# A change to a kernel

A Trainium2 kernel in Tile. Each change is traced through the code before it is run; then its result is given, and at the end why.

## The inputs

From the reference program:

~~~python
D_MODEL = 1024
BATCH = 1
SEQ = 2048
DEPTH = 1
MIX_WIDTH = D_MODEL
CONV_WIDTH = MIX_WIDTH // 2
SGU_WIDTH = MIX_WIDTH - CONV_WIDTH
HEAD_DIM = 64
CONV_HEADS = CONV_WIDTH // HEAD_DIM
SGU_HEADS = SGU_WIDTH // HEAD_DIM
CONV_K = 3
CHUNK = 128
IN_COLS = 3 * CONV_WIDTH + 2 * SGU_WIDTH
D_FF = ((8 * D_MODEL // 3 + 255) // 256) * 256
N_MOD = 6
EPS = 1e-6
kernel_name = "hybrid_shortconv_chunked_sgu_adaln"
_first_inputs = setup_inputs
_narrow_inputs = setup_inputs
_drawn_inputs = setup_inputs
def setup_inputs(seed: int = 0) -> dict:
    key = jax.random.key(seed)
    ks = jax.random.split(key, 20)
    f32 = jnp.float32
    nrm = lambda k, shape, scale: jax.random.normal(k, shape, f32) * scale
    gain = lambda k, shape: 1.0 + 0.02 * jax.random.normal(k, shape, f32)
    return {
        "x": nrm(ks[0], (BATCH, SEQ, D_MODEL), 1.0),
        "c": nrm(ks[1], (BATCH, D_MODEL), 1.0),
        "w_mod": nrm(ks[2], (DEPTH, D_MODEL, N_MOD * D_MODEL), D_MODEL ** -0.5),
        "b_mod": nrm(ks[3], (DEPTH, N_MOD * D_MODEL), 0.01),
        "norm_mix": gain(ks[4], (DEPTH, D_MODEL)),
        "w_in": nrm(ks[5], (DEPTH, D_MODEL, IN_COLS), D_MODEL ** -0.5),
        "conv_w": nrm(ks[6], (DEPTH, CONV_K, CONV_WIDTH), CONV_K ** -0.5),
        "v_norm": gain(ks[7], (DEPTH, SGU_WIDTH)),
        "w_s": nrm(ks[8], (DEPTH, SGU_HEADS, CHUNK, CHUNK), CHUNK ** -0.5),
        "b_s": gain(ks[9], (DEPTH, SGU_HEADS, CHUNK)),
        "out_norm_a": gain(ks[10], (DEPTH, CONV_WIDTH)),
        "out_norm_b": gain(ks[11], (DEPTH, SGU_WIDTH)),
        "w_out": nrm(ks[12], (DEPTH, MIX_WIDTH, D_MODEL), MIX_WIDTH ** -0.5),
        "norm_ffn": gain(ks[13], (DEPTH, D_MODEL)),
        "w_up": nrm(ks[14], (DEPTH, D_MODEL, 2 * D_FF), D_MODEL ** -0.5),
        "w_down": nrm(ks[15], (DEPTH, D_FF, D_MODEL), D_FF ** -0.5),
        "norm_final": gain(ks[16], (D_MODEL,)),
    }
def setup_inputs(seed=0):
    import zlib
    import numpy as np
    out = dict(_first_inputs(seed))
    spreads = {}
    factors = {'b_mod': 3.433,
     'norm_mix': 3.884,
     'v_norm': 8.0,
     'b_s': 8.0,
     'out_norm_a': 7.032,
     'out_norm_b': 7.067,
     'norm_ffn': 4.388,
     'norm_final': 2.906}
    for name, (base, spread) in spreads.items():
        noise = np.random.default_rng([zlib.crc32(name.encode()), seed]).standard_normal(out[name].shape)
        drawn = base * np.exp(spread * noise) if base else spread * noise
        out[name] = __import__('jax').numpy.asarray(drawn.astype(out[name].dtype))
    for name, factor in factors.items():
        out[name] = (out[name] * factor).astype(out[name].dtype)
    return out
def setup_inputs(seed=0):
    out = dict(_narrow_inputs(seed))
    wider = {'v_norm': 6.12, 'b_s': 4.27, 'out_norm_a': 3.33, 'out_norm_b': 3.36, 'norm_final': 3.24}
    for name, times in wider.items():
        mean = out[name].mean()
        out[name] = (mean + times * (out[name] - mean)).astype(out[name].dtype)
    return out
def setup_inputs(seed=0):
    import zlib
    import numpy as np
    out = dict(_drawn_inputs(seed))
    spreads = {}
    factors = {}
    for name, (base, spread) in spreads.items():
        noise = np.random.default_rng([zlib.crc32(name.encode()), seed]).standard_normal(out[name].shape)
        drawn = base * np.exp(spread * noise) if base else spread * noise
        out[name] = __import__('jax').numpy.asarray(drawn.astype(out[name].dtype))
    for name, factor in factors.items():
        out[name] = (out[name] * factor).astype(out[name].dtype)
    return out
~~~

## The kernel

This version passes the check below.

~~~python
from contextlib import ExitStack
import concourse.bass as bass
import concourse.tile as tile
from concourse import mybir
from concourse.masks import make_identity
from concourse._compat import with_exitstack
F32 = mybir.dt.float32
F32R = mybir.dt.float32r
AF = mybir.ActivationFunctionType
ALU = mybir.AluOpType
P = 128
S = 2048
D = 1024
CW = 512
FF = 2816
HD = 64
NH = 8
Q = 512
NQ = S // Q
NB = 2
QB = NQ // NB
KT = D // P
CT = CW // P
NJ = FF // P
EPS = 1e-6
V_NMIX, V_NFFN, V_NFIN, V_ONA, V_ONB, V_CW, V_BMOD, V_BS = 0, 8, 16, 24, 28, 32, 44, 92
NVEC = 100
U_CONV, U_V, U_U, U_OUT, U_FF = 0, 12, 16, 20, 28
NU = U_FF + 3 * NJ
@with_exitstack
def trunk_kernel(
    ctx: ExitStack,
    tc: tile.TileContext,
    xT: bass.AP,
    crow: bass.AP,
    wpair: bass.AP,
    wmodT: bass.AP,
    vecs: bass.AP,
    vnorm: bass.AP,
    wsT: bass.AP,
    wts: bass.AP,
    outT: bass.AP,
):
    nc = tc.nc
    const = ctx.enter_context(tc.tile_pool(name="const", bufs=1))
    pool = ctx.enter_context(tc.tile_pool(name="pool", bufs=1))
    psum = ctx.enter_context(tc.tile_pool(name="psum", bufs=8, space=bass.MemoryType.PSUM))
    def ps_tile(name):
        return psum.tile([P, Q], F32, tag="ps", name=name)
    def hi_lo_tile(name):
        return pool.tile([P, 2, Q], F32R, tag="hT", name=name, bufs=16)
    def quad(tag, name, bufs, dt=F32):
        return pool.tile([P, 4, Q], dt, tag=tag, name=name, bufs=bufs)
    def tmp(name):
        return pool.tile([P, Q], F32, tag="t", name=name, bufs=6)
    cb = const.tile([P, D], F32, name="cb")
    nc.sync.dma_start(cb, crow.partition_broadcast(P))
    vec = const.tile([P, NVEC], F32, name="vec")
    ones_d = const.tile([P, P], F32, name="ones_d")
    nc.vector.memset(ones_d, 1.0 / D)
    ones_c = const.tile([P, P], F32, name="ones_c")
    nc.vector.memset(ones_c, 1.0 / CW)
    eps_t = const.tile([P, 1], F32, name="eps_t")
    nc.vector.memset(eps_t, EPS)
    ident = const.tile([P, P], F32, name="ident")
    make_identity(nc, ident)
    def vcol(i):
        return vec[:, i:i + 1]
    def refine(r, ms, n):
        y = tmp("nw")[:, :n]
        a = tmp("nw2")[:, :n]
        nc.vector.tensor_mul(y, r, r)
        nc.vector.scalar_tensor_tensor(out=y, in0=ms, scalar=EPS, in1=y, op0=ALU.add, op1=ALU.mult)
        nc.vector.scalar_tensor_tensor(out=a, in0=y, scalar=-10.0 / 3.0, in1=y, op0=ALU.add, op1=ALU.mult)
        nc.vector.tensor_scalar(out=a, in0=a, scalar1=0.375, scalar2=1.875, op0=ALU.mult, op1=ALU.add)
        nc.vector.tensor_mul(r, r, a)
    def square_into(acc, src, first, add=None):
        if first:
            nc.scalar.activation(acc, src, AF.Square)
        else:
            sq = tmp("sq")[:, :src.shape[-1]]
            nc.scalar.activation(sq, src, AF.Square)
            (add or nc.vector).tensor_add(acc, acc, sq)
    def acc_tile(name):
        return pool.tile([P, Q], F32, tag="acc", name=name, bufs=3)
    def rms_rows(sums, ones, name):
        n = sums[0].shape[-1]
        ms = ps_tile(f"ms_{name}")[:, :n]
        for k, s in enumerate(sums):
            nc.tensor.matmul(ms, ones, s, start=k == 0, stop=k == len(sums) - 1)
        return rms_finish(ms, n, name)
    def rms_finish(ms, n, name):
        r = pool.tile([P, Q], F32, tag="R", name=f"R_{name}", bufs=2)[:, :n]
        nc.scalar.activation(r, ms, AF.Abs_reciprocal_sqrt, bias=eps_t)
        refine(r, ms, n)
        return r
    def split(dst, src, sub=None):
        nc.scalar.copy(dst[:, 0, :], src)
        (sub or nc.vector).tensor_sub(dst[:, 1, :], src, dst[:, 0, :].bitcast(F32))
    def weight(u, name, sub=None):
        raw = pool.tile([P, 1024], F32, tag="raw", name=f"raw_{name}", bufs=3)
        nc.sync.dma_start(raw, wts[u])
        w = pool.tile([P, 2, 1024], F32R, tag="w", name=f"w_{name}", bufs=5)
        split(w, raw, sub)
        return w
    def mm3(ps, l_hi, l_lo, r_hi, r_lo, start, stop):
        nc.tensor.matmul(ps, l_hi, r_hi, start=start, stop=False)
        nc.tensor.matmul(ps, l_hi, r_lo, start=False, stop=False)
        nc.tensor.matmul(ps, l_lo, r_hi, start=False, stop=stop)
    mod = const.tile([P, 48], F32, name="mod")
    gain = const.tile([P, 2, KT], F32, name="gain")
    def modulation(t, w):
        nc.vector.scalar_tensor_tensor(
            out=w, in0=w, scalar=1.0, in1=cb, op0=ALU.mult, op1=ALU.mult, accum_out=mod[:, t:t + 1]
        )
        nc.vector.tensor_add(mod[:, t:t + 1], mod[:, t:t + 1], vcol(V_BMOD + t))
    def gains(i, g0, kt):
        nc.vector.scalar_tensor_tensor(
            out=gain[:, i, kt:kt + 1], in0=mod[:, 24 * i + 8 + kt:24 * i + 9 + kt], scalar=1.0,
            in1=vcol(g0 + kt), op0=ALU.add, op1=ALU.mult,
        )
    todo = list(range(16, 48))
    def more_modulation(n):
        for _ in range(min(n, len(todo))):
            t = todo.pop(0)
            raw = pool.tile([P, 1024], F32, tag="raw", name=f"wm_{t}", bufs=3)
            nc.sync.dma_start(raw, wmodT[t - 16])
            modulation(t, raw)
            if 32 <= t < 40:
                gains(1, V_NFFN, t - 32)
    def modulated(src, r, i, kt, name):
        u = tmp(f"u_{name}")
        sh = mod[:, 24 * i + kt:24 * i + kt + 1]
        h = hi_lo_tile(f"h_{name}")
        nc.vector.scalar_tensor_tensor(
            out=u, in0=src, scalar=gain[:, i, kt:kt + 1], in1=r, op0=ALU.mult, op1=ALU.mult
        )
        nc.scalar.activation(h[:, 0, :], u, AF.Identity, bias=sh)
        nc.vector.scalar_tensor_tensor(
            out=h[:, 1, :], in0=u, scalar=sh, in1=h[:, 0, :].bitcast(F32), op0=ALU.add, op1=ALU.subtract
        )
        return h
    def load_x(q):
        xs = []
        for kt in range(KT):
            xt = pool.tile([P, Q], F32, tag="xin", name=f"xin_{q}_{kt}", bufs=8)
            nc.sync.dma_start(xt, xT[q, :, kt, :])
            xs.append(xt)
        return xs
    def x_squares(q, xs, add=None):
        acc = acc_tile(f"sx_{q}")
        for kt in range(KT):
            square_into(acc, xs[kt], kt == 0, add)
        return acc
    halo = const.tile([P, CT, 2], F32, name="halo")
    nc.vector.memset(halo, 0.0)
    ws_sb = const.tile([P, NH, P], F32, name="ws_sb")
    vn_b = const.tile([P, CW], F32, name="vn_b")
    def sgu_consts():
        nc.sync.dma_start(ws_sb, wsT)
        nc.gpsimd.affine_select(
            out=ws_sb, in_=ws_sb, compare_op=ALU.is_ge, fill=0.0, base=0,
            pattern=[[0, NH], [1, P]], channel_multiplier=-1,
        )
        nc.sync.dma_start(vn_b, vnorm.partition_broadcast(P))
    def project(ps, w, hq, kts=range(KT)):
        for kt in kts:
            sl = slice(kt * P, kt * P + P)
            mm3(ps, w[:, 0, sl], w[:, 1, sl], hq[kt][:, 0, :], hq[kt][:, 1, :], kt == 0, kt == KT - 1)
    class Conv:
        def __init__(self, b):
            self.b = b
            self.ya = None
        def gate(self, ct, i, cg, hc, bg):
            b = self.b
            if self.ya is None:
                self.ya = [quad("x1", f"ya_{b}_{k}", 4) for k in range(QB)]
                self.acc = [acc_tile(f"sa_{b}_{k}") for k in range(QB)]
            cgs = tmp(f"cg_{b}_{ct}_{i}")
            nc.scalar.copy(cgs, cg)
            z = pool.tile([P, Q + 2], F32, tag="xin", name=f"z_{b}_{ct}_{i}", bufs=8)
            nc.vector.tensor_copy(z[:, 0:2], halo[:, ct, :])
            nc.vector.tensor_mul(z[:, 2:], hc, cgs)
            nc.vector.tensor_copy(halo[:, ct, :], z[:, Q:Q + 2])
            t = tmp(f"cv_{b}_{ct}_{i}")
            nc.scalar.mul(t, z[:, 0:Q], vcol(V_CW + ct))
            for k in (1, 2):
                nc.vector.scalar_tensor_tensor(
                    out=t, in0=z[:, k:k + Q], scalar=vcol(V_CW + 4 * k + ct), in1=t,
                    op0=ALU.mult, op1=ALU.add,
                )
            y = self.ya[i][:, ct, :]
            nc.vector.tensor_mul(y, bg, t)
            square_into(self.acc[i], y, ct == 0)
        def normalise(self, i):
            r = rms_rows([self.acc[i]], ones_c, f"a{self.b}_{i}")
            for ct in range(CT):
                nc.vector.tensor_mul(self.ya[i][:, ct, :], self.ya[i][:, ct, :], r)
        def split(self, i):
            return [scaled_split(self.ya[i][:, ct, :], vcol(V_ONA + ct), f"ya_{self.b}_{i}_{ct}")
                    for ct in range(CT)]
        def unit(self, u):
            return weight(U_CONV + u, f"c{self.b}_{u}")
        def ps(self, u, i):
            return ps_tile(f"c{self.b}_{u}_{i}")
        def rest(self, u0, pss, hT, extra):
            for u in range(u0, 3 * CT):
                w = self.unit(u)
                row = []
                for i in range(QB):
                    ps = self.ps(u, i)
                    project(ps, w, hT[i])
                    row.append(ps)
                pss.append(row)
                extra()
                if u % 3 == 2:
                    for i in range(QB):
                        self.gate(u // 3, i, *[row[i] for row in pss])
                    pss = []
    def scaled_split(src, col, name):
        h = hi_lo_tile(name)
        nc.scalar.mul(h[:, 0, :], src, col)
        nc.vector.scalar_tensor_tensor(
            out=h[:, 1, :], in0=src, scalar=col, in1=h[:, 0, :].bitcast(F32), op0=ALU.mult, op1=ALU.subtract
        )
        return h
    def token_rms(t, name):
        n = Q // P
        ms = pool.tile([P, n], F32, tag="ms", name=f"ms_{name}", bufs=2)
        for c in range(n):
            sq = tmp(f"sq_{name}")
            nc.scalar.activation(sq, t[:, c, :], AF.Square, accum_out=ms[:, c:c + 1])
        nc.vector.tensor_scalar_mul(ms, ms, 1.0 / CW)
        r = pool.tile([P, n], F32, tag="rt", name=f"rt_{name}", bufs=2)
        nc.scalar.activation(r, ms, AF.Abs_reciprocal_sqrt, bias=eps_t)
        refine(r, ms, n)
        return r
    def token_major(hq, ws, out, name, after=lambda c: None):
        for c in range(Q // P):
            ps = ps_tile(f"{name}_{c}")
            csl = slice(c * P, c * P + P)
            for kt in range(KT):
                h, w = hq[kt], ws[kt // 2]
                ksl = slice((kt % 2) * CW, (kt % 2) * CW + CW)
                mm3(ps, h[:, 0, csl], h[:, 1, csl], w[:, 0, ksl], w[:, 1, ksl], kt == 0, kt == KT - 1)
            nc.scalar.activation(out[:, c, :], ps, AF.Gelu_apprx_tanh)
            after(c)
    def spatial_gate(u, vn, name):
        pss = []
        for hp in range(NH // 2):
            ps = ps_tile(f"mx_{name}_{hp}").rearrange("p (h c d) -> p h c d", h=2, d=HD)
            for k in range(2):
                h = 2 * hp + k
                dsl = slice(h * HD, h * HD + HD)
                nc.tensor.matmul(ps[:, k], ws_sb[:, h, :], vn[:, :, dsl], start=True, stop=True)
            for k in range(2):
                h = 2 * hp + k
                dsl = slice(h * HD, h * HD + HD)
                nc.vector.scalar_tensor_tensor(
                    out=u[:, :, dsl], in0=ps[:, k], scalar=vcol(V_BS + h), in1=u[:, :, dsl],
                    op0=ALU.add, op1=ALU.mult,
                )
        r = token_rms(u, f"y_{name}")
        for c in range(Q // P):
            nc.vector.tensor_scalar_mul(u[:, c, :], u[:, c, :], r[:, c:c + 1])
    def channel_major(y, name):
        out = []
        for ct in range(CT):
            ps = ps_tile(f"tr_{name}_{ct}")
            for c in range(Q // P):
                csl = slice(c * P, c * P + P)
                nc.tensor.transpose(ps[:, csl], y[:, c, ct * P:ct * P + P], ident)
            out.append(scaled_split(ps, vcol(V_ONB + ct), f"yb_{name}_{ct}"))
        return out
    def mixer(b, hT, conv):
        wv = [weight(U_V + k, f"v{b}_{k}") for k in range(4)]
        vn = []
        for i in range(QB):
            v = quad("x1", f"v_{b}_{i}", 4)
            def after(c):
                if i == 0 and c in (1, 2):
                    conv.normalise(c - 1)
                if i == 0:
                    more_modulation(2)
            token_major(hT[i], wv, v, f"v{b}_{i}", after)
            r = token_rms(v, f"v{b}_{i}")
            for c in range(Q // P):
                nc.vector.scalar_tensor_tensor(
                    out=v[:, c, :], in0=v[:, c, :], scalar=r[:, c:c + 1], in1=vn_b, op0=ALU.mult, op1=ALU.mult
                )
            vn.append(v)
        more_modulation(len(todo))
        wu = [weight(U_U + k, f"u{b}_{k}") for k in range(4)]
        us = [quad("g", f"u_{b}_{i}", 3) for i in range(QB)]
        y = []
        token_major(hT[0], wu, us[0], f"u{b}_0")
        spatial_gate(us[0], vn[0], f"{b}_0")
        y.append(conv.split(0))
        def after(c):
            if c == 2:
                y[0] += channel_major(us[0], f"{b}_0")
        token_major(hT[1], wu, us[1], f"u{b}_1", after)
        spatial_gate(us[1], vn[1], f"{b}_1")
        y.append(conv.split(1))
        return y, lambda: channel_major(us[1], f"{b}_1")
    def out_proj(b, y, late):
        xq = [[quad("x1", f"x1_{b}_{i}_{k}", 4) for k in range(2)] for i in range(QB)]
        for k in range(2):
            for i in range(QB):
                nc.sync.dma_start(xq[i][k], xT[b * QB + i, :, 4 * k:4 * k + 4, :])
        x1 = [[xq[i][dt // 4][:, dt % 4, :] for dt in range(KT)] for i in range(QB)]
        acc = [acc_tile(f"s1_{b}_{i}") for i in range(QB)]
        h2 = [[], []]
        for grp in range(2):
            ws = [weight(U_OUT + 4 * grp + k, f"o{b}_{grp}_{k}") for k in range(4)]
            for i in range(QB):
                for k in range(4):
                    dt = 4 * grp + k
                    ps = ps_tile(f"o{b}_{i}_{dt}")
                    project(ps, ws[k], y[i])
                    x = x1[i][dt]
                    nc.vector.scalar_tensor_tensor(
                        out=x, in0=ps, scalar=mod[:, 16 + dt:17 + dt], in1=x, op0=ALU.mult, op1=ALU.add
                    )
                    square_into(acc[i], x, dt == 0)
                    if (grp, i, k) == (0, 0, 1):
                        y[1] += late()
                    if (grp, i) == (1, 1):
                        if k == 0:
                            r = rms_rows([acc[0]], ones_d, f"1{b}_0")
                        for kt in ((), (0, 1, 2), (3, 4, 5), (6, 7))[k]:
                            h2[0].append(modulated(x1[0][kt], r, 1, kt, f"2_{b}_0_{kt}"))
        def second():
            r = rms_rows([acc[1]], ones_d, f"1{b}_1")
            return lambda: [modulated(x1[1][kt], r, 1, kt, f"2_{b}_1_{kt}") for kt in range(KT)]
        return x1, h2, second
    class Up:
        def __init__(self, b, j):
            self.b, self.j = b, j
            self.w = [weight(U_FF + 3 * j + k, f"gu{b}_{j}_{k}") for k in range(2)]
            self.g = quad("g", f"g_{b}_{j}", 3, F32R)
        def run(self, i, h, mid=lambda: None, late=lambda: None):
            pss = []
            for k in range(2):
                ps = ps_tile(f"gu{self.b}_{self.j}_{i}_{k}")
                project(ps, self.w[k], h)
                pss.append(ps)
                if k == 0:
                    mid()
            late()
            s = tmp(f"s_{self.b}_{self.j}_{i}")
            nc.scalar.activation(s, pss[0], AF.Silu)
            nc.vector.tensor_mul(s, pss[1], s)
            split(self.g[:, 2 * i:2 * i + 2, :], s)
    class Down:
        def __init__(self, b, ups, x1):
            self.b, self.ups, self.x1 = b, ups, x1
            self.w = [weight(U_FF + 3 * u.j + 2, f"d{b}_{u.j}") for u in ups]
        def run(self, i, lead=0, after=lambda dt: None, sl=slice(0, Q)):
            n = len(self.ups)
            pss = {}
            def part(dt, k):
                if k == 0:
                    pss[dt] = ps_tile(f"d{self.b}_{self.ups[0].j}_{i}_{dt}")[:, sl]
                dsl = slice(dt * P, dt * P + P)
                w, g = self.w[k], self.ups[k].g
                mm3(pss[dt], w[:, 0, dsl], w[:, 1, dsl], g[:, 2 * i, sl], g[:, 2 * i + 1, sl],
                    k == 0, k == n - 1)
            for dt in range(lead):
                part(dt, 0)
            for dt in range(KT):
                for k in range(1 if dt < lead else 0, n):
                    part(dt, k)
                x = self.x1[i][dt][:, sl]
                nc.vector.scalar_tensor_tensor(
                    out=x, in0=pss[dt], scalar=mod[:, 40 + dt:41 + dt], in1=x, op0=ALU.mult, op1=ALU.add
                )
                after(dt)
    def final(b, i, dt, x1, r, sl=slice(0, Q), eng=None):
        x = x1[i][dt][:, sl]
        nc.vector.scalar_tensor_tensor(
            out=x, in0=x, scalar=vcol(V_NFIN + dt), in1=r, op0=ALU.mult, op1=ALU.mult
        )
        nc.sync.dma_start(outT[b * QB + i, :, dt, sl], x)
    def ffn(b, x1, h2, second, before_last, last):
        ups = [Up(b, 0), Up(b, 1)]
        later = []
        ups[0].run(0, h2[0], mid=lambda: later.append(second()))
        h2[1] = later[0]()
        ups[1].run(0, h2[0])
        ups[0].run(1, h2[1])
        ups[1].run(1, h2[1])
        for j in range(2, NJ, 2):
            nxt = Up(b, j)
            for i in range(QB):
                nxt.run(i, h2[i])
            down = Down(b, ups, x1)
            for i in range(QB):
                down.run(i)
            ups = [nxt, Up(b, j + 1)]
            if j + 2 < NJ:
                for i in range(QB):
                    ups[1].run(i, h2[i])
            if j + 4 == NJ:
                before_last()
        last(ups, Down(b, ups, x1))
    def start():
        ms = [ps_tile(f"ms_x{q}") for q in range(QB)]
        xs = [load_x(0)]
        nc.scalar.activation(cb, cb, AF.Silu)
        nc.sync.dma_start(vec, vecs)
        for kt in range(KT):
            sq = tmp(f"sq0_{kt}")
            nc.scalar.activation(sq, xs[0][kt], AF.Square)
            nc.tensor.matmul(ms[0], ones_d, sq, start=kt == 0, stop=kt == KT - 1)
        conv = Conv(0)
        pss = [[None] * QB for _ in range(4)]
        for i in range(QB):
            for u in range(4):
                pss[u][i] = conv.ps(u, i)
        ws = []
        hT = [[], []]
        r = [rms_finish(ms[0], Q, "x0")]
        for kt in range(KT):
            pair = pool.tile([P, 2, D], F32, tag="x1", name=f"wp_{kt}", bufs=4)
            nc.sync.dma_start(pair, wpair[kt])
            modulation(kt, pair[:, 0, :])
            modulation(8 + kt, pair[:, 1, :])
            gains(0, V_NMIX, kt)
            if kt < 4:
                ws.append(weight(U_CONV + kt, f"c0_{kt}", nc.gpsimd))
            hT[0].append(modulated(xs[0][kt], r[0], 0, kt, f"1_0_{kt}"))
            for u, w in enumerate(ws):
                project(pss[u][0], w, hT[0], range(kt + 1) if u == kt else (kt,))
        xs.append(load_x(1))
        acc = x_squares(1, xs[1], nc.gpsimd)
        nc.tensor.matmul(ms[1], ones_d, acc, start=True, stop=True)
        r.append(rms_finish(ms[1], Q, "x1"))
        for kt in range(KT):
            hT[1].append(modulated(xs[1][kt], r[1], 0, kt, f"1_1_{kt}"))
            for u, w in enumerate(ws):
                project(pss[u][1], w, hT[1], (kt,))
        sgu_consts()
        for i in range(QB):
            conv.gate(0, i, *[pss[u][i] for u in range(3)])
        conv.rest(4, pss[3:], hT, lambda: more_modulation(3))
        return hT, conv
    nxt = {}
    def first_of_next():
        q = QB
        xs = load_x(q)
        acc = x_squares(q, xs)
        nxt["x"] = [xs]
        nxt["r"] = [rms_rows([acc], ones_d, f"x{q}")]
        nxt["h"] = [[], []]
    def transition(ups, down):
        b = 0
        x1 = down.x1
        acc = [acc_tile(f"s2_{b}_{i}") for i in range(QB)]
        ups[1].run(0, nxt["h2"][0])
        def after(dt):
            square_into(acc[0], x1[0][dt], dt == 0)
            nxt["h"][0].append(modulated(nxt["x"][0][dt], nxt["r"][0], 0, dt, f"1_{QB}_{dt}"))
        down.run(0, 4, after)
        def mid():
            r = rms_rows([acc[0]], ones_d, f"f{b}_0")
            nxt["x"].append(load_x(QB + 1))
            for dt in range(KT):
                final(b, 0, dt, x1, r)
            nxt["acc"] = x_squares(QB + 1, nxt["x"][1], nc.gpsimd)
        ups[1].run(1, nxt["h2"][1], mid=mid)
        def after(dt):
            square_into(acc[1], x1[1][dt], dt == 0)
            if dt == 0:
                nxt["r"].append(rms_rows([nxt["acc"]], ones_d, f"x{QB + 1}"))
            nxt["h"][1].append(modulated(nxt["x"][1][dt], nxt["r"][1], 0, dt, f"1_{QB + 1}_{dt}"))
        down.run(1, 4, after)
        conv = Conv(1)
        ws, pss = [], [[None] * QB for _ in range(3)]
        for i in range(QB):
            for u in range(3):
                if i == 0:
                    ws.append(conv.unit(u))
                pss[u][i] = conv.ps(u, i)
                project(pss[u][i], ws[u], nxt["h"][i])
                if (i, u) == (0, 0):
                    r = rms_rows([acc[1]], ones_d, f"f{b}_1")
                    for dt in range(KT):
                        final(b, 1, dt, x1, r)
            conv.gate(0, i, *[row[i] for row in pss])
        conv.rest(3, [], nxt["h"], lambda: None)
        nxt["conv"] = conv
    def ending(ups, down):
        b = NB - 1
        x1 = down.x1
        acc = acc_tile(f"s2_{b}_0")
        ups[1].run(0, nxt["h2"][0])
        down.run(0, 4, lambda dt: square_into(acc, x1[0][dt], dt == 0))
        def mid():
            r = rms_rows([acc], ones_d, f"f{b}_0")
            for dt in range(KT):
                final(b, 0, dt, x1, r)
        ups[1].run(1, nxt["h2"][1], mid=mid)
        n = Q // 2
        acc = acc_tile(f"s2_{b}_1")
        sls = [slice(0, n), slice(n, Q)]
        sums, rs = [[], []], []
        for half, sl in enumerate(sls):
            def after(dt):
                x = x1[1][dt][:, sl]
                if dt == KT - 1:
                    sq = tmp("sq")[:, :n]
                    nc.scalar.activation(sq, x, AF.Square)
                    sums[half] = [acc[:, sl], sq]
                else:
                    square_into(acc[:, sl], x, dt == 0)
                if half == 1:
                    if dt == 0:
                        rs.append(rms_rows(sums[0], ones_d, f"f{b}_1_0"))
                    else:
                        for t in (dt,) if dt < KT - 1 else (dt, 0):
                            final(b, 1, t, x1, rs[0], sls[0], nc.gpsimd)
            down.run(1, 4 if half == 0 else 0, after, sl)
        r = rms_rows(sums[1], ones_d, f"f{b}_1_1")
        for dt in range(KT):
            final(b, 1, dt, x1, r, sls[1], nc.gpsimd if dt % 4 == 3 else None)
    hT, conv = start()
    for b in range(NB):
        y, late = mixer(b, hT, conv)
        x1, h2, second = out_proj(b, y, late)
        nxt["h2"] = h2
        if b + 1 < NB:
            ffn(b, x1, h2, second, first_of_next, transition)
            hT, conv = nxt["h"], nxt["conv"]
        else:
            ffn(b, x1, h2, second, lambda: None, ending)
def _columns(a):
    return a.reshape(-1, P).T
def _k_tiles(w):
    return w.reshape(-1, P, w.shape[1]).transpose(1, 0, 2)
def _layouts(x, c, w_mod, b_mod, norm_mix, w_in, conv_w, v_norm, w_s, b_s,
             out_norm_a, out_norm_b, w_out, norm_ffn, w_up, w_down, norm_final):
    import numpy as np
    units = []
    for ct in range(CT):
        for k in (1, 2, 0):
            o = k * CW + ct * P
            units.append(_k_tiles(w_in[0][:, o:o + P]))
    for o in (2048, 1536):
        for k in range(4):
            units.append(_k_tiles(w_in[0][2 * k * P:(2 * k + 2) * P, o:o + CW]))
    for dt in range(KT):
        units.append(_k_tiles(w_out[0][:, dt * P:dt * P + P]))
    for j in range(NJ):
        units.append(_k_tiles(w_up[0][:, j * P:j * P + P]))
        units.append(_k_tiles(w_up[0][:, FF + j * P:FF + j * P + P]))
        units.append(w_down[0][j * P:j * P + P])
    pairs = w_mod[0].T.reshape(6, KT, P, D)[:2].transpose(1, 2, 0, 3)
    vecs = np.concatenate(
        [_columns(norm_mix[0]), _columns(norm_ffn[0]), _columns(norm_final), _columns(out_norm_a[0]),
         _columns(out_norm_b[0]), _columns(conv_w[0].reshape(-1)), _columns(b_mod[0]), b_s[0].T], axis=1)
    return {
        "xT": x[0].T.reshape(KT, P, NQ, Q).transpose(2, 1, 0, 3),
        "crow": c[0],
        "wpair": pairs,
        "wmodT": w_mod[0].T.reshape(48, P, D)[16:],
        "vecs": vecs,
        "vnorm": v_norm[0],
        "wsT": w_s[0].transpose(2, 0, 1),
        "wts": np.stack([u.reshape(P, 1024) for u in units]),
    }
def kernel(**inputs):
    import numpy as np
    import concourse.bacc as bacc
    from concourse.bass_utils import run_bass_kernel_spmd
    nc = bacc.Bacc("TRN2", target_bir_lowering=False, num_devices=1, dynamic_dma_scratch_size=1024)
    arrays, args = {}, []
    for name, a in _layouts(**{k: np.asarray(v) for k, v in inputs.items()}).items():
        a = np.ascontiguousarray(a)
        arrays[f"in_{name}"] = a
        args.append(nc.dram_tensor(f"in_{name}", a.shape, mybir.dt.from_np(a.dtype), kind="ExternalInput").ap())
    out = nc.dram_tensor("outT", (NQ, P, KT, Q), F32, kind="ExternalOutput").ap()
    with tile.TileContext(nc) as tc:
        trunk_kernel(tc, *args, out)
    r = run_bass_kernel_spmd(nc, [arrays], core_ids=[0])
    got = r.results[0]["outT"]
    return np.ascontiguousarray(got.transpose(0, 3, 2, 1)).reshape(1, S, D)
~~~

## The check

Each version is built for the chip and then run in the instruction-level simulator with its race detector on. The run must end, and the outputs must be finite and agree with the reference within bounds. A version can fail by a data race, a semaphore race, a deadlock, NaN or inf, wrong values, a read of memory that it has not written, or a refusal by the build. The simulator fills memory that was never written with NaN and refuses most reads of bytes that still belong to an earlier tile. Tile gives a tile its slot at its first write; tiles of one tag take their slots in the order in which the code first writes them, while other ready work may be reordered; a deadlock over slots is found when the kernel is built.

## Change 1, to the kernel above

~~~diff
--- before.py
+++ after.py
@@ -23,6 +23,7 @@
 CT = CW // P
 NJ = FF // P
 EPS = 1e-6
+HS = 0.375 ** 0.2
 V_NMIX, V_NFFN, V_NFIN, V_ONA, V_ONB, V_CW, V_BMOD, V_BS = 0, 8, 16, 24, 28, 32, 44, 92
 NVEC = 100
 U_CONV, U_V, U_U, U_OUT, U_FF = 0, 12, 16, 20, 28
@@ -54,26 +55,27 @@
     def tmp(name):
         return pool.tile([P, Q], F32, tag="t", name=name, bufs=6)
     cb = const.tile([P, D], F32, name="cb")
-    nc.sync.dma_start(cb, crow.partition_broadcast(P))
     vec = const.tile([P, NVEC], F32, name="vec")
     ones_d = const.tile([P, P], F32, name="ones_d")
     nc.vector.memset(ones_d, 1.0 / D)
     ones_c = const.tile([P, P], F32, name="ones_c")
     nc.vector.memset(ones_c, 1.0 / CW)
     eps_t = const.tile([P, 1], F32, name="eps_t")
-    nc.vector.memset(eps_t, EPS)
+    nc.vector.memset(eps_t, EPS * HS ** -2)
     ident = const.tile([P, P], F32, name="ident")
     make_identity(nc, ident)
     def vcol(i):
         return vec[:, i:i + 1]
-    def refine(r, ms, n):
-        y = tmp("nw")[:, :n]
-        a = tmp("nw2")[:, :n]
+    def rsqrt_into(r, ms, n):
+        nc.scalar.activation(r, ms, AF.Abs_reciprocal_sqrt, bias=eps_t, scale=HS ** -2)
+        y = tmp("y")[:, :n]
+        a = tmp("a")[:, :n]
         nc.vector.tensor_mul(y, r, r)
         nc.vector.scalar_tensor_tensor(out=y, in0=ms, scalar=EPS, in1=y, op0=ALU.add, op1=ALU.mult)
-        nc.vector.scalar_tensor_tensor(out=a, in0=y, scalar=-10.0 / 3.0, in1=y, op0=ALU.add, op1=ALU.mult)
-        nc.vector.tensor_scalar(out=a, in0=a, scalar1=0.375, scalar2=1.875, op0=ALU.mult, op1=ALU.add)
-        nc.vector.tensor_mul(r, r, a)
+        nc.vector.scalar_tensor_tensor(
+            out=a, in0=y, scalar=-10.0 / 3.0 * HS ** 2, in1=y, op0=ALU.add, op1=ALU.mult
+        )
+        nc.vector.scalar_tensor_tensor(out=r, in0=a, scalar=5.0 * HS ** 4, in1=r, op0=ALU.add, op1=ALU.mult)
     def square_into(acc, src, first, add=None):
         if first:
             nc.scalar.activation(acc, src, AF.Square)
@@ -83,24 +85,25 @@
             (add or nc.vector).tensor_add(acc, acc, sq)
     def acc_tile(name):
         return pool.tile([P, Q], F32, tag="acc", name=name, bufs=3)
-    def rms_rows(sums, ones, name):
+    def rms_rows(sums, ones, name, ms=None):
         n = sums[0].shape[-1]
-        ms = ps_tile(f"ms_{name}")[:, :n]
+        ms = (ms or ps_tile(f"ms_{name}"))[:, :n]
         for k, s in enumerate(sums):
             nc.tensor.matmul(ms, ones, s, start=k == 0, stop=k == len(sums) - 1)
         return rms_finish(ms, n, name)
     def rms_finish(ms, n, name):
         r = pool.tile([P, Q], F32, tag="R", name=f"R_{name}", bufs=2)[:, :n]
-        nc.scalar.activation(r, ms, AF.Abs_reciprocal_sqrt, bias=eps_t)
-        refine(r, ms, n)
+        rsqrt_into(r, ms, n)
         return r
     def split(dst, src, sub=None):
         nc.scalar.copy(dst[:, 0, :], src)
         (sub or nc.vector).tensor_sub(dst[:, 1, :], src, dst[:, 0, :].bitcast(F32))
+    def weight_tile(name):
+        return pool.tile([P, 2, 1024], F32R, tag="w", name=f"w_{name}", bufs=5)
     def weight(u, name, sub=None):
         raw = pool.tile([P, 1024], F32, tag="raw", name=f"raw_{name}", bufs=3)
         nc.sync.dma_start(raw, wts[u])
-        w = pool.tile([P, 2, 1024], F32R, tag="w", name=f"w_{name}", bufs=5)
+        w = weight_tile(name)
         split(w, raw, sub)
         return w
     def mm3(ps, l_hi, l_lo, r_hi, r_lo, start, stop):
@@ -128,25 +131,28 @@
             modulation(t, raw)
             if 32 <= t < 40:
                 gains(1, V_NFFN, t - 32)
-    def modulated(src, r, i, kt, name):
-        u = tmp(f"u_{name}")
+    def scaled(dst, src, r, i, kt):
+        nc.vector.scalar_tensor_tensor(
+            out=dst, in0=src, scalar=gain[:, i, kt:kt + 1], in1=r, op0=ALU.mult, op1=ALU.mult
+        )
+    def shifted(u, i, kt, name):
         sh = mod[:, 24 * i + kt:24 * i + kt + 1]
         h = hi_lo_tile(f"h_{name}")
-        nc.vector.scalar_tensor_tensor(
-            out=u, in0=src, scalar=gain[:, i, kt:kt + 1], in1=r, op0=ALU.mult, op1=ALU.mult
-        )
         nc.scalar.activation(h[:, 0, :], u, AF.Identity, bias=sh)
         nc.vector.scalar_tensor_tensor(
             out=h[:, 1, :], in0=u, scalar=sh, in1=h[:, 0, :].bitcast(F32), op0=ALU.add, op1=ALU.subtract
         )
         return h
+    def modulated(src, r, i, kt, name):
+        u = tmp(f"u_{name}")
+        scaled(u, src, r, i, kt)
+        return shifted(u, i, kt, name)
+    def load_x_tile(q, kt):
+        xt = pool.tile([P, Q], F32, tag="xin", name=f"xin_{q}_{kt}", bufs=8)
+        nc.sync.dma_start(xt, xT[q, :, kt, :])
+        return xt
     def load_x(q):
-        xs = []
-        for kt in range(KT):
-            xt = pool.tile([P, Q], F32, tag="xin", name=f"xin_{q}_{kt}", bufs=8)
-            nc.sync.dma_start(xt, xT[q, :, kt, :])
-            xs.append(xt)
-        return xs
+        return [load_x_tile(q, kt) for kt in range(KT)]
     def x_squares(q, xs, add=None):
         acc = acc_tile(f"sx_{q}")
         for kt in range(KT):
@@ -163,10 +169,10 @@
             pattern=[[0, NH], [1, P]], channel_multiplier=-1,
         )
         nc.sync.dma_start(vn_b, vnorm.partition_broadcast(P))
-    def project(ps, w, hq, kts=range(KT)):
-        for kt in kts:
-            sl = slice(kt * P, kt * P + P)
-            mm3(ps, w[:, 0, sl], w[:, 1, sl], hq[kt][:, 0, :], hq[kt][:, 1, :], kt == 0, kt == KT - 1)
+    def project(ps, w, hq, sl=slice(0, Q)):
+        for kt in range(KT):
+            ksl = slice(kt * P, kt * P + P)
+            mm3(ps, w[:, 0, ksl], w[:, 1, ksl], hq[kt][:, 0, sl], hq[kt][:, 1, sl], kt == 0, kt == KT - 1)
     class Conv:
         def __init__(self, b):
             self.b = b
@@ -199,8 +205,11 @@
         def split(self, i):
             return [scaled_split(self.ya[i][:, ct, :], vcol(V_ONA + ct), f"ya_{self.b}_{i}_{ct}")
                     for ct in range(CT)]
-        def unit(self, u):
-            return weight(U_CONV + u, f"c{self.b}_{u}")
+        def unit(self, u, sub=None):
+            return weight(U_CONV + u, f"c{self.b}_{u}", sub)
+        def first(self, n):
+            m = n - n % 3
+            return [(u, i) for us in (range(m), range(m, n)) for i in range(QB) for u in us]
         def ps(self, u, i):
             return ps_tile(f"c{self.b}_{u}_{i}")
         def rest(self, u0, pss, hT, extra):
@@ -232,8 +241,7 @@
             nc.scalar.activation(sq, t[:, c, :], AF.Square, accum_out=ms[:, c:c + 1])
         nc.vector.tensor_scalar_mul(ms, ms, 1.0 / CW)
         r = pool.tile([P, n], F32, tag="rt", name=f"rt_{name}", bufs=2)
-        nc.scalar.activation(r, ms, AF.Abs_reciprocal_sqrt, bias=eps_t)
-        refine(r, ms, n)
+        rsqrt_into(r, ms, n)
         return r
     def token_major(hq, ws, out, name, after=lambda c: None):
         for c in range(Q // P):
@@ -308,6 +316,7 @@
         for k in range(2):
             for i in range(QB):
                 nc.sync.dma_start(xq[i][k], xT[b * QB + i, :, 4 * k:4 * k + 4, :])
+        nxt["xq"] = xq
         x1 = [[xq[i][dt // 4][:, dt % 4, :] for dt in range(KT)] for i in range(QB)]
         acc = [acc_tile(f"s1_{b}_{i}") for i in range(QB)]
         h2 = [[], []]
@@ -339,19 +348,18 @@
             self.b, self.j = b, j
             self.w = [weight(U_FF + 3 * j + k, f"gu{b}_{j}_{k}") for k in range(2)]
             self.g = quad("g", f"g_{b}_{j}", 3, F32R)
-        def run(self, i, h, mid=lambda: None, late=lambda: None):
+        def run(self, i, h, mid=lambda: None, sl=slice(0, Q)):
             pss = []
             for k in range(2):
-                ps = ps_tile(f"gu{self.b}_{self.j}_{i}_{k}")
-                project(ps, self.w[k], h)
+                ps = ps_tile(f"gu{self.b}_{self.j}_{i}_{k}")[:, sl]
+                project(ps, self.w[k], h, sl=sl)
                 pss.append(ps)
                 if k == 0:
                     mid()
-            late()
-            s = tmp(f"s_{self.b}_{self.j}_{i}")
+            s = tmp(f"s_{self.b}_{self.j}_{i}")[:, sl]
             nc.scalar.activation(s, pss[0], AF.Silu)
             nc.vector.tensor_mul(s, pss[1], s)
-            split(self.g[:, 2 * i:2 * i + 2, :], s)
+            split(self.g[:, 2 * i:2 * i + 2, sl], s)
     class Down:
         def __init__(self, b, ups, x1):
             self.b, self.ups, self.x1 = b, ups, x1
@@ -376,13 +384,14 @@
                     out=x, in0=pss[dt], scalar=mod[:, 40 + dt:41 + dt], in1=x, op0=ALU.mult, op1=ALU.add
                 )
                 after(dt)
-    def final(b, i, dt, x1, r, sl=slice(0, Q), eng=None):
-        x = x1[i][dt][:, sl]
+    def final(x, dt, r):
         nc.vector.scalar_tensor_tensor(
             out=x, in0=x, scalar=vcol(V_NFIN + dt), in1=r, op0=ALU.mult, op1=ALU.mult
         )
-        nc.sync.dma_start(outT[b * QB + i, :, dt, sl], x)
-    def ffn(b, x1, h2, second, before_last, last):
+    def store(b, i, xq, dt, n, sl=slice(0, Q)):
+        d0 = dt + 1 - n
+        nc.sync.dma_start(outT[b * QB + i, :, d0:dt + 1, sl], xq[i][d0 // 4][:, d0 % 4:d0 % 4 + n, sl])
+    def ffn(b, x1, h2, second, early, last):
         ups = [Up(b, 0), Up(b, 1)]
         later = []
         ups[0].run(0, h2[0], mid=lambda: later.append(second()))
@@ -394,6 +403,7 @@
             nxt = Up(b, j)
             for i in range(QB):
                 nxt.run(i, h2[i])
+                early(j, i)
             down = Down(b, ups, x1)
             for i in range(QB):
                 down.run(i)
@@ -401,139 +411,168 @@
             if j + 2 < NJ:
                 for i in range(QB):
                     ups[1].run(i, h2[i])
-            if j + 4 == NJ:
-                before_last()
         last(ups, Down(b, ups, x1))
     def start():
+        n = 4
         ms = [ps_tile(f"ms_x{q}") for q in range(QB)]
-        xs = [load_x(0)]
-        nc.scalar.activation(cb, cb, AF.Silu)
+        conv = Conv(0)
+        pss = [[None] * QB for _ in range(n)]
+        for u, i in conv.first(n):
+            pss[u][i] = conv.ps(u, i)
+        xs = [load_x(0), None]
+        nc.sync.dma_start(cb, crow.partition_broadcast(P))
         nc.sync.dma_start(vec, vecs)
         for kt in range(KT):
             sq = tmp(f"sq0_{kt}")
             nc.scalar.activation(sq, xs[0][kt], AF.Square)
             nc.tensor.matmul(ms[0], ones_d, sq, start=kt == 0, stop=kt == KT - 1)
-        conv = Conv(0)
-        pss = [[None] * QB for _ in range(4)]
-        for i in range(QB):
-            for u in range(4):
-                pss[u][i] = conv.ps(u, i)
-        ws = []
+        nc.scalar.activation(cb, cb, AF.Silu)
         hT = [[], []]
-        r = [rms_finish(ms[0], Q, "x0")]
-        for kt in range(KT):
+        r = [None, None]
+        ws = [weight_tile(f"c0_k{k}") for k in range(KT // 2)]
+        def load(kt):
             pair = pool.tile([P, 2, D], F32, tag="x1", name=f"wp_{kt}", bufs=4)
             nc.sync.dma_start(pair, wpair[kt])
+            raw = pool.tile([P, 1024], F32, tag="raw", name=f"raw_c0_k{kt}", bufs=3)[:, :n * P]
+            nc.sync.dma_start(
+                raw.rearrange("p (u c) -> p u c", u=n),
+                wts[U_CONV:U_CONV + n, :, kt * P:kt * P + P].rearrange("u p c -> p u c"),
+            )
+            if kt == 2:
+                xs[1] = load_x(1)
             modulation(kt, pair[:, 0, :])
             modulation(8 + kt, pair[:, 1, :])
             gains(0, V_NMIX, kt)
-            if kt < 4:
-                ws.append(weight(U_CONV + kt, f"c0_{kt}", nc.gpsimd))
-            hT[0].append(modulated(xs[0][kt], r[0], 0, kt, f"1_0_{kt}"))
-            for u, w in enumerate(ws):
-                project(pss[u][0], w, hT[0], range(kt + 1) if u == kt else (kt,))
-        xs.append(load_x(1))
-        acc = x_squares(1, xs[1], nc.gpsimd)
-        nc.tensor.matmul(ms[1], ones_d, acc, start=True, stop=True)
-        r.append(rms_finish(ms[1], Q, "x1"))
+            split(ws[kt // 2][:, :, (kt % 2) * n * P:(kt % 2 + 1) * n * P], raw, nc.gpsimd)
+        def step(i, kt):
+            hT[i].append(modulated(xs[i][kt], r[i], 0, kt, f"1_{i}_{kt}"))
+            h, w = hT[i][kt], ws[kt // 2]
+            for u in range(n):
+                o = (kt % 2 * n + u) * P
+                mm3(pss[u][i], w[:, 0, o:o + P], w[:, 1, o:o + P], h[:, 0, :], h[:, 1, :],
+                    kt == 0, kt == KT - 1)
         for kt in range(KT):
-            hT[1].append(modulated(xs[1][kt], r[1], 0, kt, f"1_1_{kt}"))
-            for u, w in enumerate(ws):
-                project(pss[u][1], w, hT[1], (kt,))
+            load(kt)
+            if kt == 0:
+                r[0] = rms_finish(ms[0], Q, "x0")
+            step(0, kt)
+            if kt == 3:
+                acc = x_squares(1, xs[1], nc.gpsimd)
+            if kt == 4:
+                nc.tensor.matmul(ms[1], ones_d, acc, start=True, stop=True)
+                r[1] = rms_finish(ms[1], Q, "x1")
+            if kt >= 5:
+                step(1, 2 * (kt - 5))
+                step(1, 2 * (kt - 5) + 1)
+        step(1, 6)
+        step(1, 7)
         sgu_consts()
         for i in range(QB):
             conv.gate(0, i, *[pss[u][i] for u in range(3)])
-        conv.rest(4, pss[3:], hT, lambda: more_modulation(3))
+        conv.rest(n, pss[3:], hT, lambda: more_modulation(3))
         return hT, conv
     nxt = {}
-    def first_of_next():
+    def early(j, i):
         q = QB
-        xs = load_x(q)
-        acc = x_squares(q, xs)
-        nxt["x"] = [xs]
-        nxt["r"] = [rms_rows([acc], ones_d, f"x{q}")]
-        nxt["h"] = [[], []]
+        if j + 6 == NJ and i == 0:
+            xs = load_x(q)
+            nxt["x"] = [xs]
+            nxt["acc"] = x_squares(q, xs)
+        if j + 4 == NJ and i == 0:
+            r = rms_rows([nxt["acc"]], ones_d, f"x{q}")
+            for kt in range(KT):
+                scaled(nxt["x"][0][kt], nxt["x"][0][kt], r, 0, kt)
+            nxt["h"] = [[], []]
     def transition(ups, down):
         b = 0
-        x1 = down.x1
+        x1, xq, h2, h = down.x1, nxt["xq"], nxt["h2"], nxt["h"]
         acc = [acc_tile(f"s2_{b}_{i}") for i in range(QB)]
-        ups[1].run(0, nxt["h2"][0])
+        ups[1].run(0, h2[0])
+        xs = []
         def after(dt):
-            square_into(acc[0], x1[0][dt], dt == 0)
-            nxt["h"][0].append(modulated(nxt["x"][0][dt], nxt["r"][0], 0, dt, f"1_{QB}_{dt}"))
+            square_into(acc[0], x1[0][dt], dt == 0, nc.gpsimd)
+            h[0].append(shifted(nxt["x"][0][dt], 0, dt, f"1_{QB}_{dt}"))
+            xs.append(load_x_tile(QB + 1, dt))
         down.run(0, 4, after)
-        def mid():
-            r = rms_rows([acc[0]], ones_d, f"f{b}_0")
-            nxt["x"].append(load_x(QB + 1))
-            for dt in range(KT):
-                final(b, 0, dt, x1, r)
-            nxt["acc"] = x_squares(QB + 1, nxt["x"][1], nc.gpsimd)
-        ups[1].run(1, nxt["h2"][1], mid=mid)
+        ups[1].run(1, h2[1])
+        sx = x_squares(QB + 1, xs, nc.gpsimd)
+        r0 = rms_rows([acc[0]], ones_d, f"f{b}_0")
+        conv = Conv(1)
+        n = 4
+        ws = [conv.unit(u, nc.gpsimd) for u in range(3)]
+        r3 = []
         def after(dt):
-            square_into(acc[1], x1[1][dt], dt == 0)
-            if dt == 0:
-                nxt["r"].append(rms_rows([nxt["acc"]], ones_d, f"x{QB + 1}"))
-            nxt["h"][1].append(modulated(nxt["x"][1][dt], nxt["r"][1], 0, dt, f"1_{QB + 1}_{dt}"))
+            square_into(acc[1], x1[1][dt], dt == 0, nc.gpsimd)
+            final(x1[0][dt], dt, r0)
+            if dt % 4 == 3:
+                store(b, 0, xq, dt, 4)
+            if dt == 3:
+                r3.append(rms_rows([sx], ones_d, f"x{QB + 1}"))
         down.run(1, 4, after)
-        conv = Conv(1)
-        ws, pss = [], [[None] * QB for _ in range(3)]
+        ws.append(conv.unit(3, nc.gpsimd))
+        pss = [[None] * QB for _ in range(n)]
+        ms = ps_tile(f"ms_f{b}_1")
+        for u, i in conv.first(n):
+            pss[u][i] = conv.ps(u, i)
         for i in range(QB):
-            for u in range(3):
-                if i == 0:
-                    ws.append(conv.unit(u))
-                pss[u][i] = conv.ps(u, i)
-                project(pss[u][i], ws[u], nxt["h"][i])
+            for u in range(n):
+                project(pss[u][i], ws[u], h[i])
                 if (i, u) == (0, 0):
-                    r = rms_rows([acc[1]], ones_d, f"f{b}_1")
+                    for kt in range(KT):
+                        h[1].append(modulated(xs[kt], r3[0], 0, kt, f"1_{QB + 1}_{kt}"))
+                if (i, u) == (0, 2):
+                    r1 = rms_rows([acc[1]], ones_d, f"f{b}_1", ms)
+                    conv.gate(0, 0, *[row[0] for row in pss[:3]])
                     for dt in range(KT):
-                        final(b, 1, dt, x1, r)
-            conv.gate(0, i, *[row[i] for row in pss])
-        conv.rest(3, [], nxt["h"], lambda: None)
+                        final(x1[1][dt], dt, r1)
+                        if dt % 4 == 3:
+                            store(b, 1, xq, dt, 4)
+                if (i, u) == (1, 2):
+                    conv.gate(0, 1, *[row[1] for row in pss[:3]])
+        conv.rest(n, pss[3:], h, lambda: None)
         nxt["conv"] = conv
     def ending(ups, down):
         b = NB - 1
-        x1 = down.x1
-        acc = acc_tile(f"s2_{b}_0")
-        ups[1].run(0, nxt["h2"][0])
-        down.run(0, 4, lambda dt: square_into(acc, x1[0][dt], dt == 0))
-        def mid():
-            r = rms_rows([acc], ones_d, f"f{b}_0")
-            for dt in range(KT):
-                final(b, 0, dt, x1, r)
-        ups[1].run(1, nxt["h2"][1], mid=mid)
+        x1, xq, h2 = down.x1, nxt["xq"], nxt["h2"]
         n = Q // 2
-        acc = acc_tile(f"s2_{b}_1")
-        sls = [slice(0, n), slice(n, Q)]
-        sums, rs = [[], []], []
-        for half, sl in enumerate(sls):
+        pieces = [(0, slice(0, Q)), (1, slice(0, n)), (1, slice(n, Q))]
+        for k, (i, sl) in enumerate(pieces):
+            def mid():
+                if k:
+                    i0, sl0 = pieces[k - 1]
+                    r = rms_rows(sums, ones_d, f"f{b}_{k - 1}")
+                    for dt in range(KT):
+                        final(x1[i0][dt][:, sl0], dt, r)
+                        if dt % 4 == 3:
+                            store(b, i0, xq, dt, 4, sl0)
+            ups[1].run(i, h2[i], mid, sl)
+            acc = acc_tile(f"s2_{b}_{k}")[:, sl]
+            sums = [acc]
             def after(dt):
-                x = x1[1][dt][:, sl]
-                if dt == KT - 1:
-                    sq = tmp("sq")[:, :n]
+                x = x1[i][dt][:, sl]
+                if dt < KT - 2:
+                    square_into(acc, x, dt == 0, nc.gpsimd)
+                else:
+                    sq = tmp("sq")[:, sl]
                     nc.scalar.activation(sq, x, AF.Square)
-                    sums[half] = [acc[:, sl], sq]
-                else:
-                    square_into(acc[:, sl], x, dt == 0)
-                if half == 1:
-                    if dt == 0:
-                        rs.append(rms_rows(sums[0], ones_d, f"f{b}_1_0"))
-                    else:
-                        for t in (dt,) if dt < KT - 1 else (dt, 0):
-                            final(b, 1, t, x1, rs[0], sls[0], nc.gpsimd)
-            down.run(1, 4 if half == 0 else 0, after, sl)
-        r = rms_rows(sums[1], ones_d, f"f{b}_1_1")
+                    sums.append(sq)
+            down.run(i, 4, after, sl)
+        i, sl = pieces[-1]
+        r = rms_rows(sums, ones_d, f"f{b}_2")
         for dt in range(KT):
-            final(b, 1, dt, x1, r, sls[1], nc.gpsimd if dt % 4 == 3 else None)
+            final(x1[i][dt][:, sl], dt, r)
+            if dt % 2:
+                store(b, i, xq, dt, 2, sl)
     hT, conv = start()
     for b in range(NB):
         y, late = mixer(b, hT, conv)
         x1, h2, second = out_proj(b, y, late)
         nxt["h2"] = h2
         if b + 1 < NB:
-            ffn(b, x1, h2, second, first_of_next, transition)
+            ffn(b, x1, h2, second, early, transition)
             hT, conv = nxt["h"], nxt["conv"]
         else:
-            ffn(b, x1, h2, second, lambda: None, ending)
+            ffn(b, x1, h2, second, lambda j, i: None, ending)
 def _columns(a):
     return a.reshape(-1, P).T
 def _k_tiles(w):
~~~

### Trace

1. The hunks, in order.
- `HS = 0.375 ** 0.2`: new constant.
- The DMA into `cb` leaves the top. `eps_t` becomes `EPS * HS ** -2`. `refine` becomes `rsqrt_into`, with two tiles of tag `t` and four VectorE ops.
- `rms_rows` takes an optional PSUM tile `ms`; `weight_tile` is factored out (tag `w`, 5 slots).
- `modulated` splits into `scaled` and `shifted`; `load_x_tile` (tag `xin`, 8 slots).
- `project` loses `kts` and gains a column slice `sl`.
- `Conv.unit` takes `sub`; `Conv.first` gives a PSUM tile order.
- `token_rms` calls `rsqrt_into`.
- `out_proj` stores `nxt["xq"]`.
- `Up.run` gains `sl` and loses `late`.
- `final` and `store` are separated; `ffn` calls `early(j, i)`.
- `start` is rewritten: four `w` tiles by k-pair, `load_x(1)` at `kt == 2`, `x_squares(1, …)` at `kt == 3`, `ms[1]` at `kt == 4`. Tags `xin`, `t`, `x1`, `raw`, `w`, `ps`, `R`, `acc`, `hT`.
- `early`, `transition` and `ending` are rewritten, and the main loop passes `early`.

2. Does `rsqrt_into` compute the old value? The activation sees `(ms + EPS) / H²`, so `r = H·r0`. Then `y = H²·y0`, with `y0 = (ms+EPS)·r0²`. Next `a = H⁴(y0 − 10/3)y0`, and the result is `(a + 5H⁴)·H·r0 = H⁵(y0² − 10/3·y0 + 5)·r0`. With `H⁵ = 0.375` this is `0.375(y0 − 10/3)y0 + 1.875` times `r0`, the old polynomial. The third op reads PSUM at most once (`ms`). The values match.

3. `cb`: `dma_start(cb, …)` and `activation(cb, cb, AF.Silu)` both precede `load(0)`, the first caller of `modulation`. It is written before it is read.

4. Weights in `start`. `raw[:, :512]` holds units 0 to 3 at k-tile `kt`, laid out `p u c`. `split` writes `ws[kt // 2]` at columns `(kt % 2)·512` to `+512`. `step` reads `o = (kt % 2 * 4 + u) * 128`. For kt = 0, u = 0 that is 0:128; for kt = 3, u = 2 it is `ws[1]` 768:896; for kt = 7, u = 3 it is `ws[3]` 896:1024. All lie inside the half written. GpSimd's `tensor_sub` touches SBUF only. Four tiles fit in five slots. `step(1, 5)` at kt = 7 reads `ws[2]`, written at kt = 5.

5. PSUM in `start`. Ten tiles are declared on 8 slots, but a slot comes at the first write. `ms[0]` is freed after `rms_finish`; `pss[0..3][0]` take 4; `ms[1]` is a fifth and is freed after `r[1]`; `pss[0..3][1]` bring the count to 8. The banks suffice.

6. Tag `xin` in `start`, 8 slots. `load_x(0)` fills all 8 with `xs[0][0..7]`. The last reader of `xs[0][kt]` is `scaled(u, src, r, i, kt)` inside `step(0, kt)`. In the passing code `load_x(1)` and `x_squares(1, …)` came after all eight such steps. Now `xs[1] = load_x(1)` stands in `load(2)`. By hand:
- `xs[1][0]`, `xs[1][1]` take the slots freed by steps 0 and 1.
- `xs[1][2]`, `xs[1][3]` take those freed by steps 2 and 3.
- `xs[1][4]` finds `xs[0][4..7]` and `xs[1][0..3]` holding all 8.
Can one of `xs[1][0..3]` be released early? Their last readers are `step(1, 0..3)`, which need `r[1]`, and that needs the sum over all eight `xs[1]` tiles. They stay. So `xs[1][4]` waits for `step(0, 4)`. Alone this might be solved by reordering, since the `load(3..7)` DMAs use other tags.

7. Can `step(0, 4)` run first? Its `scaled` is the first write of `u = tmp("u_1_0_4")`, tag `t`. At `kt == 3` the code runs `x_squares(1, xs[1], nc.gpsimd)`. For kt = 1 to 7 `square_into` does `sq = tmp("sq")` and `activation(sq, src, AF.Square)`, also tag `t`. The code's write order on `t` is `u_1_0_3`, seven `sq` for `xs[1][1..7]`, then `u_1_0_4`. Tiles of one tag are first written in code order. Hence:
- `u_1_0_4` waits for the `sq` of `xs[1][4]`.
- That `sq` reads `xs[1][4]`, whose DMA needs an `xin` slot.
- A slot frees only through `step(0, 4..7)`, whose `u` tiles all come after that `sq`, or through `step(1, …)`, which needs the finished `acc`.
The cycle is closed whatever the timing, and free `t` slots do not help, because the order binds and not the count. This is a deadlock over slots, found when the kernel is built.

8. `early`, with NJ = 22. At j = 16 it loads `xs` and squares into one `acc` tile; at j = 18 it forms `r` and scales in place. `xin` is free during the feed-forward. `transition` then applies only `shifted`, which gives the value of the old `modulated`.

9. `transition`, by tag.
- `xin`: `load_x_tile(QB + 1, dt)` follows `shifted` of tile `dt`, one release per load. `z` in `conv.gate(0, 0)` follows the eight `modulated(xs[kt], …)`.
- `hT`: `h[0]` replaces `h2[0]` after `ups[1].run(0)`; `h[1]` comes after `ups[1].run(1)`. Sixteen at most.
- `w`: after `ups[1].run(1)`, two `down` tiles plus three units make 5; unit 3 follows `down.run(1)`.
- `acc`: `acc[0]`, `sx`, `acc[1]` make 3; the two `sa` tiles come after `sx` and `acc[0]` were read.
- `R`: `r0` and `r3` are live together; `r1` comes after the last `final(…, r0)`.
- `ps`: three `pss[u][0]`, `ms`, the gate, then `pss[3][0]` and four more.
- `x1`: `ya` needs a slot, and `store(b, 0, …)` has released `xq[0]`.
`ms or ps_tile(…)` takes the truth value of a tile; the lines deciding that are not printed.

10. `store`: dt = 3, n = 4 gives d0 = 0, `xq[i][0][:, 0:4]`; dt = 7 gives `xq[i][1][:, 0:4]`. With n = 2, dt = 7 gives d0 = 6, `xq[i][1][:, 2:4]`. Each range follows its `final` calls.

11. `ending`. `mid` runs inside `ups[1].run`, before `sums = [acc]` is rebound, so it reads the previous piece's `acc` and two `sq`. Each piece writes `g[:, 2i:2i+2, sl]` before `down.run` reads the same `sl`. Two held `t` tiles plus `y` and `a` fit in 6 slots.

12. Weighing. Steps 2 to 5 and 8 to 11 show no fault. Steps 6 and 7 show a cycle between `xin` and `t` in `start` that holds on every schedule and is met before any instruction runs. The forecast is a deadlock reported by the build.

Verdict before the run: it deadlocks (chance of passing: 6 in 100).

### Result

The version deadlocked.

~~~text
DeadlockException: Deadlock detected!
Tile xin_1_4_216 (needed by I-217, InstDMACopy from kernel.py::152) is waiting for a slot of tag 'xin' of pool 'pool' (bufs=8); all of that tag's slots are held by xin_0_4_101, xin_0_5_103, xin_0_6_105, xin_0_7_107, xin_1_0_208, xin_1_1_210, xin_1_2_212, xin_1_3_214.
Tile w_c0_5_656 (needed by I-657, InstTensorCopy from kernel.py::99) is waiting for a slot of tag 'w' of pool 'pool' (bufs=5); all of that tag's slots are held by w_c0_4_589, w_c0_k0_136, w_c0_k1_137, w_c0_k2_138, w_c0_k3_139.
Tile wm_25_871 (needed by I-872, InstDMACopy from kernel.py::130) is waiting for a slot of tag 'raw' of pool 'pool' (bufs=3); all of that tag's slots are held by raw_c0_5_654, raw_c0_6_749, raw_c0_7_816.
If the tiles on a line above must be live at the same time, raise bufs= for their tag or give some of them another tag.
  line 622, in kernel: with tile.TileContext(nc) as tc:
~~~

## Trying a fix

Steps 6 and 7 found this: xin_1_4_216 is the tile `xs[1][4]`, and the eight holders are `xs[0][4..7]` and `xs[1][0..3]`. The repair needs slots for `xs[1]` independent of `step(0, 4)`; tag `g` is idle in `start`. The `w` and `raw` waits follow.

~~~diff
--- before.py
+++ after.py
@@ -440,5 +440,8 @@
             )
             if kt == 2:
-                xs[1] = load_x(1)
+                xq = [quad("g", f"xin_1_{k}", 3) for k in range(2)]
+                for k in range(2):
+                    nc.sync.dma_start(xq[k], xT[1, :, 4 * k:4 * k + 4, :])
+                xs[1] = [xq[t // 4][:, t % 4, :] for t in range(KT)]
             modulation(kt, pair[:, 0, :])
             modulation(8 + kt, pair[:, 1, :])
~~~

Two quads hold the eight tiles in three idle `g` slots, so their loads, the squares and then `step(0, 4)` can proceed. The pool total stays the same. `us` takes `g` slots after `step(1, 7)` has read the quads. Tracing already finished before the deadlock, so `ms or ps_tile(...)` raised nothing. The main risk is a second slot cycle in `transition` or `ending`, though counting tags there shows none. Chance of passing: 87 in 100.

The patched version passed the check.

The run confirms that the build orders every instruction and the outputs pass; it was not run on a chip. The patch cures the fault and keeps the early load and the interleaved steps. It gives up the eight separate loads for two. Three `g` slots less two quads leave one, so `us[0]` needs no slot of the quads. The other two waits are gone as well with the slots of `w` and `raw` unchanged, so they followed from the `xin` wait.

## Why change 1 failed

The deciding rule is the check's stated one: tiles of one tag are first written in the order in which the code writes them. Free slots of tag `t` therefore do not let the `u` of a later step pass an earlier `sq`. Before the change, `load_x(1)` and `x_squares(1, …)` stood after all eight `modulated(xs[0][kt], …)` calls, so every reader that frees an `xin` slot came first.

On a chip. The build stops while the instructions are being ordered, so no program exists and nothing reaches a chip.

The trace in hindsight. Steps 6 and 7 decided it and hold. The `t` link of step 7 rests on the stated write-order rule; the message does not print it. Step 9 left `ms or ps_tile(…)` open on unprinted lines; the patched version keeps that line and passes, so it does no harm here. That version also keeps `rsqrt_into`, `early`, `transition`, `store` and `ending`, so its pass agrees with steps 2 to 5 and 8 to 11 in the simulator, though no run tested those hunks alone. The trace named no second fault, and none showed.

To carry over. When a load is moved earlier into a tag whose slots are all still held, list the reader that releases each holder, and check that enough of these readers can run while the load still waits. A reader cannot when it, or work it depends on, uses the waiting load or first writes a tile of a tag in which a consumer of that load stands ahead of it in code order.
